# A change to a kernel

A Trainium2 kernel in Tile. Each change is traced through the code before it is run; then its result is given, and at the end why.

## The inputs

From the reference program:

~~~python
D_MODEL = 1024
BATCH = 1
SEQ = 1024
DEPTH = 2
DEC_BATCH = 8
DEC_SEQ = 1
PAST_LEN = 512
PAGE_SIZE = 128
H_A = 4
DH_A = 64
H_B = 4
DK_B = 128
DV_B = 128
H_C = 8
DH_C = 64
H_D = 4
DK_D = 64
DV_D = 128
D_FF = 4 * D_MODEL
NUM_BUCKETS = 32
MAX_DISTANCE = 128
Q_BLOCK = 128
CHUNK = 64
EPS = 1e-6
NEG = -1e30
N_EVEN = (DEPTH + 1) // 2
N_ODD = DEPTH // 2
W_A = H_A * 2 * DH_A
W_B = H_B * DV_B
W_C = H_C * DH_C
W_D = H_D * DV_D
SPLIT_EVEN = (W_A, W_A, W_A, H_B * DK_B, H_B * DK_B, W_B, W_B)
SPLIT_ODD = (W_C, W_C, W_C, H_C, H_D * DK_D, H_D * DK_D, W_D, H_D, H_D, W_D)
D_IN_EVEN = sum(SPLIT_EVEN)
D_IN_ODD = sum(SPLIT_ODD)
kernel_name = 'hybrid_diffattn_hgrn2_fox_mlstm_step'
_first_inputs = setup_inputs
_narrow_inputs = setup_inputs
~~~

The reference program's inputs, by name, type and shape:

~~~text
x_prompt: float32 [1, 1024, 1024]
x_sample: float32 [8, 1, 1024]
cache_k_a: float32 [1, 40, 128, 4, 128]
cache_v_a: float32 [1, 40, 128, 4, 128]
state_s_b: float32 [1, 8, 4, 128, 128]
cache_k_c: float32 [1, 40, 128, 8, 64]
cache_v_c: float32 [1, 40, 128, 8, 64]
cache_logf_c: float32 [1, 40, 128, 8]
state_c_d: float32 [1, 8, 4, 64, 128]
state_n_d: float32 [1, 8, 4, 64]
state_m_d: float32 [1, 8, 4]
page_table: int32 [8, 4]
norm_mix: float32 [2, 1024]
w_in_even: float32 [1, 1024, 3584]
lambda_q1: float32 [1, 64]
lambda_k1: float32 [1, 64]
lambda_q2: float32 [1, 64]
lambda_k2: float32 [1, 64]
subln_a: float32 [1, 128]
rel_bias: float32 [32, 4]
lb_param: float32 [3, 512]
gnorm_b: float32 [1, 128]
w_out_even: float32 [1, 1024, 1024]
w_in_odd: float32 [1, 1024, 3088]
b_f_c: float32 [1, 8]
b_i_d: float32 [1, 4]
b_f_d: float32 [1, 4]
gnorm_d: float32 [1, 128]
w_out_odd: float32 [1, 1024, 1024]
norm_mlp: float32 [2, 1024]
w_up: float32 [2, 1024, 4096]
w_down: float32 [2, 4096, 1024]
norm_final: float32 [1024]
~~~

## The kernel

This version passes the check below. Parts that the changes do not touch are left out, as marked.

~~~python
import math
from contextlib import ExitStack
import numpy as np
import concourse.bass as bass
import concourse.tile as tile
from concourse import mybir
from concourse._compat import with_exitstack
F32 = mybir.dt.float32
F32R = mybir.dt.float32r
BF16 = mybir.dt.bfloat16
I32 = mybir.dt.int32
AF = mybir.ActivationFunctionType
# ... lines 13 to 17 left out
T = NP + NS
TB = 344
NTB = T // TB
KC = D // 128
# ... lines 22 to 29 left out
LAG = 2
# ... lines 31 to 34 left out
class Tags:
    def __init__(self, pools, tags):
        self.pools, self.where = pools, {t: p for p, ts in zip(pools, tags) for t in ts.split()}
    def tile(self, shape, dt, name, tag=None, **kw):
        pool = self.where.get(tag or name, self.pools[-1])
        return pool.tile(shape, dt, name=name, tag=tag or name, **kw)
class Step:
    def __init__(self, tc, ctx, I, O):
        self.tc, self.nc, self.I, self.O = tc, tc.nc, I, O
# ... lines 44 to 48 left out
        self.wl = ent(tc.tile_pool(name="wl", bufs=2))
        self.A = ent(tc.tile_pool(name="A", bufs=1))
        self.dr = ent(tc.tile_pool(name="dr", bufs=1, space=bass.MemoryType.DRAM))
        cp = self.cp
        self.ident = cp.tile([128, 128], F32, name="ident")
        nc.sync.dma_start(self.ident[:], I["c_ident"])
        self.ones = cp.tile([128, 128], F32, name="ones")
        nc.gpsimd.memset(self.ones[:], 1.0)
        self.col = cp.tile([128, NCOL], F32, name="col")
        nc.sync.dma_start(self.col[:], I["cols"])
        self.eps = cp.tile([128, 1], F32, name="eps")
        nc.gpsimd.memset(self.eps[:], EPS)
        self.idb = cp.tile([128, 128], BF16, name="idb")
        nc.vector.tensor_copy(self.idb[:], self.ident[:])
        self.tri = cp.tile([128, 128], BF16, name="tri")
        self.rb = cp.tile([128, T], F32, name="rb")
        self.xs = self.dr.tile([128, KC, T], F32, name="xs")
        self.os = [self.dr.tile([8, 128, T], F32, name=f"os{i}") for i in range(2)]
    def pool(self, st, name, bufs=1, psum=False):
        kw = dict(space=bass.MemoryType.PSUM) if psum else {}
        return st.enter_context(self.tc.tile_pool(name=name, bufs=bufs, reuse_waits="tile", **kw))
    def pools(self, st, name, *tags):
        return Tags([self.pool(st, f"{name}{i}") for i in range(len(tags) + 1)], tags)
    def wsplit(self, src, kk, m=128, parts=None):
        nc = self.nc
        r = self.wr.tile([128, 8, 128], F32, name="wr")
        h, l = parts or (self.wh.tile([128, 8, 128], F32R, name="wh"), self.wl.tile([128, 8, 128], F32R, name="wl"))
        nc.sync.dma_start(r[:, :kk, :m], src)
        nc.scalar.activation(h[:, :kk, :m], r[:, :kk, :m], AF.Copy)
        nc.gpsimd.tensor_tensor(l[:, :kk, :m], r[:, :kk, :m], raw(h[:, :kk, :m]), op=ALU.subtract)
        return h, l
    def mm3(self, out, h, l, ah, al, ks, sl, m=128):
        nc = self.nc
        n, last = 0, 3 * len(ks) - 1
        for k in ks:
            for w, a in ((h, ah[k]), (h, al[k]), (l, ah[k])):
                nc.tensor.matmul(out, lhsT=w[:, k, :m], rhs=a[:, sl], start=(n == 0), stop=(n == last))
                n += 1
    def project(self, ps, src, evict, m=128, w=None):
        h, l = w or self.wsplit(src, KC, m)
        for tb in range(NTB):
            sl = slice(tb * TB, (tb + 1) * TB)
            pt = ps.tile([128, 512], F32, name="acc", tag="acc")
            self.mm3(pt[:m, :TB], h, l, self.xh, self.xl, range(KC), sl, m)
            evict(pt[:m, :TB], sl)
            yield
    def project_rms(self, ps, src, evict, rms, w=None):
        h, l = w or self.wsplit(src, KC)
        pts = []
        for tb in range(NTB):
            pts.append(ps.tile([128, 512], F32, name="acc", tag="acc"))
            self.mm3(pts[tb][:, :TB], h, l, self.xh, self.xl, range(KC), slice(tb * TB, (tb + 1) * TB))
# ... lines 101 to 109 stand in the diff
        nc.sync.dma_start(dst, z[:])
    def now(self, gen):
        for _ in gen:
            pass
    def tick(self, n=1.0):
        for k in ("fill", "back"):
            rate, gens = getattr(self, k)
            credit = self.credit.get(k, 0.0) + rate * n
            while credit >= 1 and gens:
                try:
                    if next(gens[0]) == "wait":
                        break
                    credit -= 1
# ... lines 123 to 131 stand in the diff
        m = dst.shape[0]
        def ev(p, sl):
            if scale is None:
                nc.vector.tensor_tensor(dst[:, sl], p, rb[:m, sl], op=ALU.mult)
            else:
                nc.vector.scalar_tensor_tensor(dst[:, sl], p, scale, rb[:m, sl], op0=ALU.mult, op1=ALU.mult)
        return ev
    def gain(self, x, n, gcol, hi, lo):
        nc = self.nc
        g = self.col[:, gcol + n:gcol + n + 1]
        for sl in [slice(tb * TB, (tb + 1) * TB) for tb in range(NTB)] if n == KC - 1 else [slice(0, T)]:
            nc.scalar.activation(hi[:, sl], x[:, sl], AF.Copy, scale=g)
            nc.vector.scalar_tensor_tensor(lo[:, sl], x[:, sl], g, raw(hi[:, sl]), op0=ALU.mult, op1=ALU.subtract)
    def sumsq(self, pool, x, n, tags=(("sq", 1), ("ld", 2))):
        nc = self.nc
        if n == 0:
            self.sq = pool.tile([128, T], F32, name="sq", tag=tags[0][0], bufs=tags[0][1])
            nc.scalar.activation(self.sq[:], x, AF.Square)
        else:
            t = pool.tile([128, T], F32, name="sqt", tag=tags[1][0], bufs=tags[1][1])
            nc.scalar.activation(t[:], x, AF.Square)
            nc.vector.tensor_tensor(self.sq[:], self.sq[:], t[:], op=ALU.add)
    def rms(self, pool, ps, sq=None, t0=0, n=T):
        nc = self.nc
        sq = self.sq if sq is None else sq
        full, rest = divmod(n, 128)
        pt = ps.tile([128, 512], F32, name="acc", tag="acc")
        for c in range(full + 1):
            w = min(128, n - 128 * c)
            nc.tensor.matmul(pt[:w, c:c + 1], lhsT=sq[:, 128 * c:128 * c + w], rhs=self.ones[:, 0:1], start=True, stop=True)
        v = pool.tile([128, 9], F32, name="rv", tag="rv")
        nc.gpsimd.memset(v[:], 1.0)
        for w, cs in ((128, slice(0, full)), (rest, slice(full, full + 1))):
            nc.vector.tensor_scalar(v[:w, cs], pt[:w, cs], 1.0 / D, EPS, op0=ALU.mult, op1=ALU.add)
        h = pool.tile([128, 9], F32, name="rp", tag="rp")
        nc.gpsimd.memset(h[:], -0.5)
        nc.gpsimd.tensor_tensor(v[:, :full + 1], v[:, :full + 1], h[:, :full + 1], op=ALU.pow)
        for g in range(0, full + 1, 4):
            pt = ps.tile([128, 512], F32, name="acc", tag="acc")
            for j, c in enumerate(range(g, min(g + 4, full + 1))):
                w = min(128, n - 128 * c)
                d = pool.tile([128, 128], F32, name="rd", tag="rd", bufs=2)
                nc.vector.tensor_scalar(d[:, :w], self.ident[:, :w], v[:, c:c + 1], None, op0=ALU.mult)
                nc.tensor.matmul(pt[:, 128 * j:128 * j + w], lhsT=self.ones[:], rhs=d[:, :w], start=True, stop=True)
            w = min(512, n - 128 * g)
            nc.scalar.copy(self.rb[:, t0 + 128 * g:t0 + 128 * g + w], pt[:, :w])
    def head_norm(self, sm, po, pm, dst, gcol, gate, n, eps=None, thr=None):
        nc = self.nc
        sq = sm.tile([128, 512], F32, name="hsq", tag="hsq")
        nc.scalar.activation(sq[:, :n], po, AF.Square)
        ms = pm.tile([128, 512], F32, name="hms", tag="m")
        nc.tensor.matmul(ms[:, :n], lhsT=self.ones[:], rhs=sq[:, :n], start=True, stop=True)
        rs = sm.tile([128, 512], F32, name="hrs", tag="hrs")
        nc.scalar.activation(rs[:, :n], ms[:, :n], AF.Ln, scale=1.0 / 128, bias=self.eps[:] if eps is None else eps)
        nc.scalar.activation(rs[:, :n], rs[:, :n], AF.Exp, scale=-0.5)
        if thr is not None:
            nc.vector.scalar_tensor_tensor(rs[:, :n], ms[:, :n], thr, rs[:, :n], op0=ALU.is_le, op1=ALU.mult)
        if gate is None:
            nc.vector.scalar_tensor_tensor(dst, po, gcol, rs[:, :n], op0=ALU.mult, op1=ALU.mult)
        else:
            nc.vector.scalar_tensor_tensor(rs[:, :n], po, gcol, rs[:, :n], op0=ALU.mult, op1=ALU.mult)
            nc.gpsimd.tensor_tensor(dst, rs[:, :n], gate, op=ALU.mult)
    def hgrn_gates(self, ph, ps, pr, first):
        nc, I = self.nc, self.I
# ... lines 196 to 209 left out
        for h in range(4):
            z = ph.tile([128, T], F32, name="z", tag="z", bufs=2)
            if h:
                self.now(self.project(ps, I["w_in_e"][16 + h], self.scaled(z)))
            else:
                self.project_rms(ps, None, self.scaled(z), lambda: self.rms(ph, pr), w=first)
# ... lines 216 to 219 left out
        for h in range(4):
            z = ph.tile([128, T], F32, name="z", tag="z", bufs=2)
            self.now(self.project(ps, I["w_in_e"][24 + h], self.scaled(z)))
# ... lines 223 to 232 left out
    def hgrn_unit(self, h, u, ph, ps):
        nc, I, O = self.nc, self.I, self.O
# ... lines 235 to 238 left out
        f, q, it = t512("hf", 4), t512("hq", 6), t512("hi", 2)
        nc.sync.dma_start(f[:], self.fS[h, :, us])
        nc.sync.dma_start(q[:], self.qbS[h, :, us])
        nc.sync.dma_start(it[:], self.ibS[h, :, us])
        k = t512("hk", 5)
        nc.scalar.activation(k[:], f[:], AF.Copy, scale=-1.0, bias=1.0)
        yield
        ir = ph.tile([128, nch, 128], F32, name="hir", tag="hir", bufs=6)
        pt = ps.tile([128, 512], F32, name="pm", tag="m")
# ... lines 248 to 250 left out
        AT = ph.tile([128, nch, 128], F32, name="hA", tag="hA", bufs=6)
        pt = ps.tile([128, 512], F32, name="pm", tag="m")
# ... lines 253 to 257 left out
        yield
        pe, pes = f[:], ph.tile([128, N], F32, name="hpe", tag="hpe", bufs=5)
        used = 0
        for li, hh in enumerate(LEVELS):
            nb = N // (2 * hh)
            v = lambda ap: ap.rearrange("p (n t) -> p n t", t=2 * hh)
            Q, K = v(q[:]), v(k[:])
            pt = ps.tile([128, 512], F32, name="pm", tag="m")
            for c in range(nch):
                n0 = c * 64 // hh
                nc.tensor.matmul(pt[:, 64 * c:64 * c + 64].rearrange("p (n t) -> p n t", t=hh), lhsT=k[:, 128 * c:128 * c + 128],
                                 rhs=Q[:, n0:n0 + 64 // hh, hh:], start=True, stop=True)
            dst = AT[:].rearrange("p c (n t) -> p c n t", t=2 * hh)[:, :, :, hh:]
            msk = self.lmask[:, li, :].rearrange("p (n t) -> p n t", t=hh).unsqueeze(1).to_broadcast([128, nch, 64 // hh, hh])
            nc.vector.copy_predicated(dst, msk, pt[:, :64 * nch].rearrange("p (c n t) -> p c n t", c=nch, t=hh))
            p2 = pe.rearrange("p (n r) -> p n r", r=2)
            nc.vector.tensor_tensor(Q[:, :, hh:], Q[:, :, hh:], p2[:, :, 0:1].to_broadcast([128, nb, hh]), op=ALU.mult)
            nc.gpsimd.tensor_tensor(K[:, :, :hh], K[:, :, :hh], p2[:, :, 1:2].to_broadcast([128, nb, hh]), op=ALU.mult)
            nxt = pes[:, used:used + nb]
            nc.vector.tensor_tensor(nxt, p2[:, :, 0], p2[:, :, 1], op=ALU.mult)
            pe, used = nxt, used + nb
            yield
        kr = ph.tile([128, nch, 128], F32, name="hkr", tag="hkr", bufs=2)
        pt = ps.tile([128, 512], F32, name="pm", tag="m")
        for c in range(nch):
            nc.tensor.transpose(pt[:, 128 * c:128 * c + 128], k[:, 128 * c:128 * c + 128], self.ident[:])
        nc.scalar.copy(kr[:].rearrange("p c t -> p (c t)"), pt[:])
        gt = t512("hg", 2)
        nc.sync.dma_start(gt[:], self.gS[h, :, us])
        yield
        S = ph.tile([128, nch - 1, 128], F32, name="hS", tag="hS", bufs=3)
        end = ph.tile([128, 128], F32, name="hE", tag="hE", bufs=4)
        pt = ps.tile([128, 512], F32, name="pm", tag="m")
        for c in range(nch):
            nc.tensor.matmul(pt[:, 128 * c:128 * c + 128], lhsT=kr[:, c, :], rhs=ir[:, c, :], start=True, stop=True)
        prev = [self.hS[h][:] if u else None] + [S[:, c, :] for c in range(nch - 1)] + [end[:]]
        for c in range(nch):
            if prev[c] is None:
                nc.vector.tensor_copy(prev[1], pt[:, 0:128])
            else:
                nc.vector.scalar_tensor_tensor(prev[c + 1], prev[c], pe[:, c:c + 1], pt[:, 128 * c:128 * c + 128], op0=ALU.mult, op1=ALU.add)
        self.hS[h] = end
        if u:
            nc.sync.dma_start(O["psb"][h], end[:])
        yield
        po = ps.tile([128, 512], F32, name="pm", tag="m")
        for c in range(nch):
            o = po[:, 128 * c:128 * c + 128]
            nc.tensor.matmul(o, lhsT=ir[:, c, :], rhs=AT[:, c, :], start=True, stop=prev[c] is None)
            if prev[c] is not None:
                nc.tensor.matmul(o, lhsT=prev[c], rhs=q[:, 128 * c:128 * c + 128], start=False, stop=True)
        ot = ph.tile([128, 512], F32, name="ho", tag="ho", bufs=2)
# ... lines 310 to 319 stand in the diff
                    next(g)
                except StopIteration:
                    live.remove(g)
                self.tick()
            step += 1
    def hgrn_sample(self, ph, ps):
        nc, I, O = self.nc, self.I, self.O
        for t, src in ((self.qb_s, self.qbS), (self.ib_s, self.ibS), (self.fb_s, self.fS), (self.gb_s, self.gS)):
            nc.sync.dma_start(t[:].rearrange("p (h b) -> p h b", b=NS), src[:, :, NP:].rearrange("h p b -> p h b"))
        pt = ps.tile([128, 512], F32, name="pm", tag="m")
        nc.tensor.transpose(pt[:32, :128], self.ib_s[:], self.ident[:])
        ri = ph.tile([32, 128], F32, name="ri", tag="row32", bufs=2)
        nc.scalar.copy(ri[:], pt[:32, :128])
        irow = self.dr.tile([4, 8, 128], F32, name="irow")
        nc.sync.dma_start(irow[:].rearrange("h b v -> (h b) v"), ri[:])
        ks = ph.tile([128, 32], F32, name="hks", tag="hks")
        nc.vector.tensor_scalar(ks[:], self.fb_s[:], -1.0, 1.0, op0=ALU.mult, op1=ALU.add)
# ... lines 337 to 343 stand in the diff
            bc = lambda t: hb(t[:])[:, :, b:b + 1].to_broadcast([128, 4, 128])
            nc.gpsimd.tensor_tensor(S[:], S[:], bc(self.fb_s), op=ALU.mult)
            nc.gpsimd.tensor_tensor(ib[:], ib[:], bc(ks), op=ALU.mult)
            nc.vector.tensor_tensor(S[:], S[:], ib[:], op=ALU.add)
            nc.sync.dma_start(O["ssb"][b].rearrange("h k v -> k h v"), S[:])
            for h in range(4):
                j = 8 * h + b
                nc.tensor.matmul(po[:, j:j + 1], lhsT=S[:, h, :], rhs=self.qb_s[:, j:j + 1], start=True, stop=True)
            yield
        ot = ph.tile([128, 32], F32, name="dO", tag="dO", bufs=2)
        self.head_norm(ph, po[:, :32], ps, ot[:], self.col[:, C_GB:C_GB + 1], self.gb_s[:], 32)
        nc.sync.dma_start(self.os[0][4:8][:, :, NP:].rearrange("h p b -> p h b"), hb(ot[:]))
    def diff_project(self, pool, ps, j):
# ... lines 357 to 365 stand in the diff
        nc.sync.dma_start(lam[:], I["lam"].unsqueeze(0).to_broadcast([128, 2, 2, 64]))
        nc.vector.tensor_tensor(lam[:, :, 0, :], lam[:, :, 0, :], lam[:, :, 1, :], op=ALU.mult)
        lc = self.cp.tile([128, 8], F32, name="lamc")
        nc.vector.tensor_reduce(lc[:, 0:2], lam[:, :, 0, :], axis=AX.X, op=ALU.add)
        nc.scalar.activation(lc[:, 0:2], lc[:, 0:2], AF.Exp, bias=self.zero[:])
        nc.vector.tensor_tensor(lc[:, 0:1], lc[:, 0:1], lc[:, 1:2], op=ALU.subtract)
        nc.vector.tensor_scalar(lc[:, 0:1], lc[:, 0:1], LAM_INIT, None, op0=ALU.add)
        nc.vector.tensor_scalar(lc[:, 1:2], lc[:, 0:1], -1.0, 1.0, op0=ALU.mult, op1=ALU.max)
        nc.vector.tensor_tensor(lc[:, 1:2], lc[:, 1:2], lc[:, 0:1], op=ALU.max)
        nc.vector.reciprocal(lc[:, 2:3], lc[:, 1:2])
        nc.vector.scalar_tensor_tensor(lc[:, 3:4], lc[:, 0:1], -1.0, lc[:, 2:3], op0=ALU.mult, op1=ALU.mult)
        nc.vector.tensor_scalar(lc[:, 4:5], lc[:, 2:3], lc[:, 2:3], EPS, op0=ALU.mult, op1=ALU.mult)
        nc.vector.tensor_scalar(lc[:, 4:5], lc[:, 4:5], LN_MIN, None, op0=ALU.max)
        nc.vector.tensor_scalar(lc[:, 5:6], lc[:, 2:3], lc[:, 2:3], FMAX, op0=ALU.mult, op1=ALU.mult)
        nc.vector.tensor_scalar(lc[:, 6:7], self.col[:, C_SUB:C_SUB + 1], 1.0 - LAM_INIT, None, op0=ALU.mult)
        self.lc = lc
        tab = ph.tile([32, 4], F32, name="tab")
        nc.sync.dma_start(tab[:], I["rel_bias"])
        oh = ph.tile([32, 384], F32, name="oh", tag="dk", bufs=3)
        nc.sync.dma_start(oh[:], I["c_oh"])
        self.tab = tab
        bd = self.dr.tile([4, 128, 384], F32, name="bd")
        self.bias = ph.tile([128, 4, 256], F32, name="bias")
        for h in range(4):
            tb = ph.tile([32, 128], F32, name="tb", tag="dq", bufs=2)
            nc.gpsimd.tensor_copy(tb[:], tab[:, h:h + 1].to_broadcast([32, 128]))
            pt = ps.tile([128, 512], F32, name="pm", tag="m")
            nc.tensor.matmul(pt[:, :384], lhsT=tb[:], rhs=oh[:], start=True, stop=True)
            bt = ph.tile([128, 384], F32, name="bt", tag="dk", bufs=3)
            nc.scalar.copy(bt[:, :256], pt[:, :256])
            nc.gpsimd.memset(bt[:, 256:], -NEG)
            nc.sync.dma_start(bd[h], bt[:])
            f = bd[h].rearrange("p w -> (p w)")
            nc.sync.dma_start(self.bias[:, h, :], f[127:127 + 383 * 128].rearrange("(p w) -> p w", w=383)[:, :256])
    def qk_parts(self, hd, q, k, K2, m=0, fox=None, Q2=None):
        nc = self.nc
        qd = hd.tile([128, NP], F32, name="qd", tag="ld", bufs=2)
        kd = hd.tile([128, NP], F32, name="kd", tag="ld", bufs=2)
        for t, s in ((qd, q), (kd, k)):
            nc.sync.dma_start(t[0:64, :], s)
            nc.sync.dma_start(t[64:128, :], s)
        Q1 = hd.tile([128, NP], F32R, name="Q1", tag="Q1", bufs=2)
        K1 = hd.tile([128, NP], F32R, name="K1", tag="K1", bufs=2)
        nc.scalar.activation(Q1[:], qd[:], AF.Copy, scale=-0.125)
        nc.scalar.activation(K1[:], kd[:], AF.Copy)
        hi, lo = slice(64 * m, 64 * m + 64), slice(64 - 64 * m, 128 - 64 * m)
        nc.gpsimd.tensor_tensor(K2[hi, :], kd[hi, :], raw(K1[hi, :]), op=ALU.subtract)
        if fox is None:
            q2, k2 = Q1[hi], K2[hi]
        else:
            nc.scalar.activation(Q2[0:64, :], qd[0:64, :], AF.Copy, scale=-0.125)
            nc.sync.dma_start(raw(K2[64:66, :]), fox)
# ... lines 418 to 420 left out
    def scores(self, S, parts, i, mask=False):
# ... lines 422 to 425 left out
        for n0 in range(0, L, 512):
            cs = slice(n0, min(n0 + 512, L))
            nc.tensor.matmul(S[:, cs], lhsT=Q1[:, qs], rhs=K1[:, cs], start=True, stop=False)
            if mask and cs.stop == L:
                nc.tensor.matmul(S[:, L - 128:L], lhsT=self.idb[:], rhs=self.tri[:], start=False, stop=False)
            nc.tensor.matmul(S[:, cs], lhsT=q2[:, qs], rhs=k2[:, cs], start=False, stop=True)
        return L
    def softmax(self, sm, S, L, e, st):
        nc = self.nc
        nc.vector.tensor_reduce(st[:, 0:1], S[:, :L], axis=AX.X, op=ALU.max)
        nc.vector.tensor_scalar(st[:, 0:1], st[:, 0:1], -0.125, None, op0=ALU.mult)
        nc.scalar.activation(e[:, :L], S[:, :L], AF.Exp, bias=st[:, 0:1], scale=0.125, accum_out=st[:, 1:2])
    def soft_neg(self, S, L, e, st, bias=None):
        nc = self.nc
        w = 0 if bias is None else bias.shape[1]
        if L > w:
            nc.vector.tensor_reduce(st[:, 0:1], S[:, :L - w], axis=AX.X, op=ALU.min)
        if w:
            nc.vector.tensor_tensor_reduce(out=S[:, L - w:L], in0=S[:, L - w:L], in1=bias, op0=ALU.add, op1=ALU.min, scale=1.0,
                                           scalar=st[:, 0:1] if L > w else -NEG, accum_out=st[:, 0:1])
        nc.scalar.activation(e[:, :L], S[:, :L], AF.Exp, bias=st[:, 0:1], scale=-1.0, accum_out=st[:, 1:2])
    def split_t(self, hd, pt, n):
        nc = self.nc
        ph = hd.tile([128, 512], F32R, name="Ph", tag="Ph", bufs=2)
# ... lines 450 to 453 left out
    def prob_t(self, hd, ps, P, g, j):
        nc = self.nc
        pt = ps.tile([128, 512], F32, name="pm", tag="m")
# ... lines 457 to 480 left out
    def diff_values(self, h, hd, ps):
        nc = self.nc
        vt = hd.tile([128, NP], F32, name="vt", tag="ld", bufs=2)
# ... lines 484 to 486 left out
        for c0 in (0, 4):
            pt = ps.tile([128, 512], F32, name="pm", tag="m")
# ... lines 489 to 494 left out
    def diff_head(self, h, hd, ps, pS, parts, nxt):
        nc = self.nc
        after = None
        for g in range(4):
# ... lines 499 to 501 left out
            for i in (2 * g, 2 * g + 1):
                st = hd.tile([128, 2, 2], F32, name="st", tag="st", bufs=4)
                es = []
                for m in range(2):
                    S = pS.tile([128, NP], F32, name="S", tag="S")
                    L = self.scores(S, parts[m], i)
                    w = min(L, 256)
                    e = hd.tile([128, NP], F32, name="e", tag="e", bufs=5)
                    self.soft_neg(S, L, e, st[:, m, :], self.bias[:, h, 256 - w:])
# ... lines 511 to 517 left out
                nc.scalar.activation(es[1][:, :L], es[1][:, :L], AF.Copy, scale=rl[:, 1:2])
# ... lines 519 to 532 left out
        nc, I = self.nc, self.I
# ... lines 534 to 536 left out
    def gather(self, dst, pool, b, j):
# ... lines 538 to 540 left out
        if self.last_gather is None:
# ... lines 542 to 545 left out
        self.last_gather = nc.sync.dma_start(dst, pool[bass.ds(page, 1), :, :].rearrange("o p f -> (o p) f")).ins
    def rows_to_dram(self, ph, ps, src, name):
        nc = self.nc
        pt = ps.tile([128, 512], F32, name="pm", tag="m")
        nc.tensor.transpose(pt[:32, :128], src, self.ident[:])
# ... lines 551 to 555 left out
    def page_scores(self, ph, cache, qrow, sc):
        nc = self.nc
        for b in range(NS):
            qb = ph.tile([128, 512], F32, name="dq", tag="dq", bufs=2)
            nc.sync.dma_start(qb[:].rearrange("p (h d) -> p h d", h=4), qrow(b))
            for j in range(PAGES):
                kt = ph.tile([128, 512], F32, name="dk", tag="dk", bufs=3)
# ... lines 563 to 565 left out
                yield
    def page_values(self, ph, cache, pB, ov):
        nc = self.nc
        for b in range(NS):
            for j in range(PAGES):
# ... lines 571 to 573 left out
                vt = ph.tile([128, 512], F32, name="dk", tag="dk", bufs=3)
# ... lines 575 to 579 left out
                yield
    def diff_sample(self, ph, ps, pS):
        nc, I, O = self.nc, self.I, self.O
# ... lines 583 to 585 left out
        yield from self.page_scores(ph, I["cache_k_a"], lambda b: qd[b].unsqueeze(0).to_broadcast([128, 4, 128]),
# ... lines 587 to 595 left out
        ohd = ph.tile([32, 513], F32, name="ohd", tag="dk", bufs=3)
        nc.sync.dma_start(ohd[:], I["c_ohd"])
        S = pS.tile([128, NP], F32, name="S", tag="S")
        nc.tensor.matmul(S[:64, 0:512], lhsT=t2, rhs=ohd[:, 0:512], start=True, stop=False)
        for j in range(PAGES):
            nc.tensor.matmul(S[:64, 128 * j:128 * j + 128], lhsT=sc[:, j, :], rhs=self.ident[:], start=False, stop=(j == PAGES - 1))
        nc.tensor.matmul(S[:64, 512:513], lhsT=t2, rhs=ohd[:, 512:513], start=True, stop=False)
        nc.tensor.matmul(S[:64, 512:513], lhsT=pr[:], rhs=self.ones[:, 0:1], start=False, stop=True)
        e = ph.tile([64, 513], F32, name="de", tag="dk", bufs=3)
        st = ph.tile([64, 2], F32, name="dst", tag="dst")
        self.softmax(ph, S[:64], 513, e, st)
# ... lines 607 to 610 left out
        p2 = ph.tile([32, 513], F32, name="dp", tag="dk", bufs=3)
# ... lines 612 to 621 left out
        yield from self.page_values(ph, I["cache_v_a"], pB, lambda j, b: o4[:, j, :, b])
        o = self.sample_out(ph, ov, pself[:].to_broadcast([128, 32]), self.va_s)
        po = ps.tile([128, 512], F32, name="pm", tag="m")
# ... lines 625 to 642 left out
        nc, I, O = self.nc, self.I, self.O
# ... lines 644 to 682 left out
    def fox_project(self, pool, ps, j):
        i, h = divmod(j, 4)
        return self.project_to(pool, ps, self.I["w_in_o"][j], (self.qS, self.O["kc"], self.O["vc"])[i][128 * h:128 * h + 128],
                               keep=(self.qc_s, self.kc_s, self.vc_s)[i][:, 8 * h:8 * h + 8])
    def mlstm_project(self, pool, ps, j):
        return self.project_to(pool, ps, self.I["w_in_o"][j], self.mS[j - 12], scale=0.125 if j in (14, 15) else None)
    def mlstm_rows(self, ph, ps, ig, lf):
        nc, I, O = self.nc, self.I, self.O
# ... lines 691 to 698 left out
        nc.vector.tensor_tensor_scan(b[:], self.smask[:4, :], lf[:, :NP], 0.0, op0=ALU.mult, op1=ALU.add)
# ... lines 700 to 713 left out
        pt = ps.tile([128, 512], F32, name="acc", tag="acc")
# ... lines 715 to 720 left out
        nc.scalar.activation(em[:], p3[:, :, 32:36], AF.Exp, scale=-1.0)
# ... lines 722 to 738 left out
    def mlstm_prompt(self, ph, ps, rows, qkv):
        nc, I, O = self.nc, self.I, self.O
# ... lines 741 to 747 left out
        for i in range(2):
            for c0 in (0, 4):
                cs = slice(128 * c0, 128 * c0 + 512)
                pt = ps.tile([128, 512], F32, name="pm", tag="m")
# ... lines 752 to 755 left out
        self.staggered([self.mlstm_chunk(c, ph, ps, rows, A, qw, wc, q, k, v) for c in range(NCH)], 3)
        for i in range(2):
            nc.sync.dma_start(O["pcd"][:, i, :], self.mC[NCH - 1][:, i, :])
    def mlstm_chunk(self, c, ph, ps, rows, A, qw, wc, q, k, v):
# ... lines 760 to 766 left out
        pw = ps.tile([128, 512], F32, name="pm", tag="m")
# ... lines 768 to 773 left out
        yield
        pv = ps.tile([128, 512], F32, name="pm", tag="m")
# ... lines 776 to 780 left out
        pk = ps.tile([128, 512], F32, name="pm", tag="m")
# ... lines 782 to 785 left out
        yield
        P = ph.tile([128, 4, 128], F32, name="mP", tag="mP", bufs=4)
        for r in range(2):
            pq = ps.tile([128, 512], F32, name="pm", tag="m")
# ... lines 790 to 793 left out
        yield
        C = self.mC[c - 1] if c else None
        pc = ps.tile([128, 512], F32, name="pm", tag="m")
# ... lines 797 to 806 left out
        yield
        pn = [ps.tile([128, 512], F32, name="pm", tag="m") for _ in range(2)]
# ... lines 809 to 814 left out
        st = ph.tile([128, 4, 4], F32, name="mst", tag="mst", bufs=4)
# ... lines 816 to 824 left out
        yield
# ... lines 826 to 829 left out
        nc.scalar.activation(rr, rr, AF.Exp, scale=-0.5)
# ... lines 831 to 834 left out
        yield
        pt = ps.tile([128, 512], F32, name="pm", tag="m")
# ... lines 837 to 841 left out
    def mlstm_sample(self, ph, ps, qkv):
        nc, I, O = self.nc, self.I, self.O
# ... lines 844 to 855 left out
        pt = ps.tile([128, 512], F32, name="pm", tag="m")
# ... lines 857 to 874 left out
        po = [ps.tile([128, 512], F32, name="pm", tag="m") for _ in range(2)]
        for b in range(NS):
# ... lines 877 to 890 left out
            yield
# ... lines 892 to 901 left out
        p2 = ps.tile([128, 512], F32, name="pm", tag="m")
# ... lines 903 to 912 left out
    def fox_values(self, i, hd, ps):
        nc = self.nc
        vt = hd.tile([128, NP], F32, name="vt", tag="ld", bufs=2)
        nc.sync.dma_start(vt[:], self.O["vc"][128 * i:128 * i + 128, :NP])
        VV = [hd.tile([128, NCH, 128], F32R, name=f"VV{r}", tag="VV", bufs=3) for r in range(2)]
        for c0 in (0, 4):
            pt = ps.tile([128, 512], F32, name="pm", tag="m")
# ... lines 920 to 927 left out
    def fox_head(self, h, hd, ps, pS, parts, VV, nxt):
        nc = self.nc
        i, r = divmod(h, 2)
        for g in range(4):
# ... lines 932 to 936 left out
            for qi in (2 * g, 2 * g + 1):
                st = hd.tile([128, 2], F32, name="st", tag="st", bufs=4)
                S = pS.tile([128, NP], F32, name="S", tag="S")
                L = self.scores(S, parts, qi, mask=True)
                e = hd.tile([128, NP], F32, name="e", tag="e", bufs=4)
                self.soft_neg(S, L, e, st)
                self.tick(L / NP)
                nc.vector.reciprocal(st[:, 1:2], st[:, 1:2])
                if r:
                    nc.scalar.activation(e[:, :L], e[:, :L], AF.Copy, scale=st[:, 1:2])
# ... lines 947 to 963 left out
    def fox_sample(self, ph, ps, pS):
        nc, I, O = self.nc, self.I, self.O
# ... lines 966 to 968 left out
        yield from self.page_scores(ph, I["cache_k_c"], lambda b: qd[b].unsqueeze(0).to_broadcast([128, 4, 128]), lambda j, b: s4[:, j, :, b])
# ... lines 970 to 988 left out
        S = pS.tile([128, NP], F32, name="S", tag="S")
        nc.tensor.matmul(S[:64, 0:512], lhsT=lfe[:].rearrange("p h b -> p (h b)"), rhs=k8[:8, :], start=True, stop=False)
        for j in range(1, PAGES):
            nc.tensor.matmul(S[:64, 0:128 * j], lhsT=lg[:, j, :], rhs=k8[:, 0:128 * j], start=False, stop=False)
        for j in range(PAGES):
            js = slice(128 * j, 128 * j + 128)
            nc.tensor.matmul(S[:64, js], lhsT=lg[:, j, :], rhs=sfx[:], start=False, stop=False)
            nc.tensor.matmul(S[:64, js], lhsT=sc[:, j, :], rhs=self.ident[:], start=False, stop=(j == PAGES - 1))
        nc.tensor.matmul(S[:64, 512:513], lhsT=pr[:], rhs=self.ones[:, 0:1], start=True, stop=True)
        e = ph.tile([64, 513], F32, name="de", tag="dk", bufs=3)
        st = ph.tile([64, 2], F32, name="dst", tag="dst")
        self.softmax(ph, S[:64], 513, e, st)
# ... lines 1001 to 1012 left out
        yield from self.page_values(ph, I["cache_v_c"], pB, lambda j, b: o4[:, j, :, b])
# ... lines 1014 to 1016 left out
    def load_parts(self, pool, src, hi, lo, tag="ld", bufs=2):
        nc = self.nc
        t = pool.tile([128, T], F32, name="ol", tag=tag, bufs=bufs)
        t = t[:, :src.shape[1]]
        nc.sync.dma_start(t, src)
        nc.scalar.activation(hi, t, AF.Copy)
        nc.vector.tensor_tensor(lo, t, raw(hi), op=ALU.subtract)
    def out_part(self, ps, w, oh, ol, blocks, xsrc=None, done=None):
        nc = self.nc
        for n in range(KC):
            if xsrc is not None:
# ... lines 1028 to 1030 left out
            for o, t0, m in blocks:
                x = self.x[n][:, t0:t0 + m]
                pt = ps.tile([128, 512], F32, name="acc", tag="acc")
                self.mm3(pt[:, :m], h, l, oh, ol, range(4), slice(o, o + m))
                nc.vector.tensor_tensor(x, pt[:, :m], x, op=ALU.add)
                yield
            if done is not None:
                done(n)
    def mlp(self, layer, mp, ps, pr, xl):
        nc, I, O = self.nc, self.I, self.O
        self.xl = xl
        last = layer == 1
        for cc in range(8):
            uh, ul = [], []
            for n in range(4):
# ... lines 1046 to 1053 left out
                for tb in range(NTB):
                    sl = slice(tb * TB, (tb + 1) * TB)
                    pt = ps.tile([128, 512], F32, name="acc", tag="acc")
# ... lines 1057 to 1072 left out
            for n in range(KC):
# ... lines 1074 to 1076 left out
                for tb in range(NTB):
                    sl = slice(tb * TB, (tb + 1) * TB)
                    pt = ps.tile([128, 512], F32, name="acc", tag="acc")
# ... lines 1080 to 1090 left out
    def finish(self, mp, ps, pr, uh, ul, wd):
        nc, I, O = self.nc, self.I, self.O
        for n in range(4, KC):
            wd.append(self.down_parts(mp, n, f"xl{n}", 1))
        for tb in range(NTB):
            sl = slice(tb * TB, (tb + 1) * TB)
            sq = mp.tile([128, TB], F32, name="fsq", tag="t", bufs=3)
            for n in range(KC):
                pt = ps.tile([128, 512], F32, name="acc", tag="acc")
# ... lines 1100 to 1116 left out
    def out_a(self, layer, hd, ps, xsrc, tag=()):
        oh = [self.A.tile([128, T], F32R, name=f"oh{k}", tag=f"A{k}") for k in range(4)]
        ol = [self.A.tile([128, T], F32R, name=f"ol{k}", tag=f"A{4 + k}") for k in range(4)]
        for k in range(4):
            self.load_parts(hd, self.os[layer][k], oh[k][:], ol[k][:], *tag)
        self.x = [None] * KC
        self.half_done = 0
        yield from self.out_part(ps, self.I["w_out"][layer, 0], oh, ol, [(tb * TB, tb * TB, TB) for tb in range(NTB)], xsrc=xsrc)
    def out_b(self, layer, hd, ps, tag=()):
        while self.half_done < 4:
            yield "wait"
        o = [self.A.tile([128, 2, 512], F32R, name=f"ob{k}", tag=f"A{k}") for k in range(4)]
        for k in range(4):
            self.load_parts(hd, self.os[layer][4 + k][:, :512], o[k][:, 0, :], o[k][:, 1, :], *tag)
        yield from self.out_part(ps, self.I["w_out"][layer, 1], [t[:, 0, :] for t in o], [t[:, 1, :] for t in o], [(0, 0, 512)])
    def mix_end(self, layer, mp, ps):
        xh, xl = [], []
        def done(n):
            xh.append(self.A.tile([128, T], F32R, name=f"xh{n}", tag=f"A{n}"))
            xl.append(mp.tile([128, T], F32R, name=f"xl{n}", tag=f"xl{n}"))
            self.gain(self.x[n][:], n, C_MLP + 8 * layer, xh[n], xl[n])
            self.sumsq(mp, self.x[n][:], n)
        n = T - 512
        oh = [mp.tile([128, T], F32R, name="uh", tag="uh", bufs=5) for _ in range(4)]
        ol = [mp.tile([128, T], F32R, name="ul", tag="ul", bufs=5) for _ in range(4)]
        for k in range(4):
            self.load_parts(mp, self.os[layer][4 + k][:, 512:], oh[k][:, :n], ol[k][:, :n])
        self.now(self.out_part(ps, self.I["w_out"][layer, 1], oh, ol, [(0, 512, n // 2), (n // 2, 512 + n // 2, n // 2)], done=done))
        self.xh = xh
        return xl
    def run(self, stop=None):
        nc, I, O = self.nc, self.I, self.O
        self.load_pages()
        self.qS = self.dr.tile([512, T], F32, name="qS")
        names = "qb_s ib_s fb_s gb_s qa_s ka_s va_s qc_s kc_s vc_s".split()
        for n in names:
            setattr(self, n, self.cp.tile([128, 32], F32, name=n))
        tri = self.cp.tile([128, 128], F32, name="trif")
        nc.sync.dma_start(tri[:], I["c_tri"])
        nc.vector.tensor_copy(self.tri[:], tri[:])
        for n in ("qbS", "ibS"):
            setattr(self, n, self.dr.tile([4, 128, T], F32, name=n))
        self.mS = self.dr.tile([8, 128, T], F32, name="mS")
        self.credit = {}
        with ExitStack() as st:
            ph, acc, pr = self.pools(st, "ph0", "lv hb hqe"), self.pool(st, "acc0", 6, True), self.pool(st, "rms", 2, True)
            self.xh, self.xl = [], []
            first = self.wsplit(I["w_in_e"][16], KC)
            for n in range(KC):
                x = ph.tile([128, T], F32, name="x0", tag="lv", bufs=4)
                nc.sync.dma_start(x[:], I["x"][:, n, :])
                self.xh.append(self.A.tile([128, T], F32R, name=f"xh{n}", tag=f"A{n}"))
                self.xl.append(self.A.tile([128, T], F32R, name=f"xl{n}", tag=f"A{8 + n}"))
                self.gain(x[:], n, C_MIX, self.xh[n], self.xl[n])
                self.sumsq(ph, x[:], n, (("hb", 2), ("hqe", 2)))
            self.hgrn_gates(ph, acc, pr, first)
            for j in (0, 4, 8):
                self.now(self.diff_project(ph, acc, j))
        with ExitStack() as st:
            pS, pm, acc = self.pool(st, "pS1", 2, True), self.pool(st, "pm1", 2, True), self.pool(st, "acc1", 1, True)
            hd = self.pools(st, "hd0", "z ld dp dk dq row32 sc ov pr tr pse oso dst", "Q1 K1 K2 bias st rl")
            self.diff_consts(hd, pm)
            qkv = [self.diff_project(hd, acc, j) for h in (1, 2, 3) for j in (h, 4 + h, 8 + h)]
            self.fill, self.back = (3.2, qkv), (0, [])
# ... lines 1181 to 1187 stand in the diff
            for h in range(4):
                parts = self.diff_head(h, hd, pm, pS, parts, lambda: nxt(h + 1))
            self.drain("fill")
# ... lines 1191 to 1204 stand in the diff
            mp, ps, pr = self.pools(st, "mp0", " ".join(f"xl{n}" for n in range(KC)), "uh ul ld"), self.pool(st, "acc2", 6, True), self.pool(st, "rms0", 2, True)
            xl = self.mix_end(0, mp, ps)
            self.mlp(0, mp, ps, pr, xl)
        with ExitStack() as st:
            ph, acc, pr = self.pool(st, "ph1"), self.pool(st, "acc3", 6, True), self.pool(st, "rms2", 2, True)
            self.rec_consts(ph)
            ig, lf = self.odd_gates(ph, acc, pr)
            for j in (0, 4, 8):
                self.now(self.fox_project(ph, acc, j))
            rows = self.mlstm_rows(ph, acc, ig, lf)
        with ExitStack() as st:
            pS, pm, acc = self.pool(st, "pS4", 2, True), self.pool(st, "pm4", 2, True), self.pool(st, "acc4", 1, True)
            hd = self.pools(st, "hd1", "z ld dp dk dq row32 sc lg sfx ov pr lfe pse oso dst lgg", "Q1 K1 K2 Q20 Q21 st")
            qkv = [self.fox_project(hd, acc, j) for h in (1, 2, 3) for j in (h, 4 + h, 8 + h)]
            self.fill, self.back = (3.2, qkv), (0, [])
            self.Q2 = [hd.tile([128, NP], F32R, name=f"Q2{r}") for r in range(2)]
            for r in range(2):
                nc.gpsimd.memset(raw(self.Q2[r][64:66, :]), 1.0)
            def nxt(h):
                if h == 2:
                    self.drain("fill")
                    self.fill = (24 / 26, [self.mlstm_project(hd, acc, j) for j in range(12, 20)])
                    self.back = (66 / 24, [self.fox_sample(hd, pm, pS)])
                return self.fox_parts(h, hd) if h < 8 else None
            parts, VV = self.fox_parts(0, hd), None
            for h in range(8):
                parts, VV = self.fox_head(h, hd, pm, pS, parts, VV, lambda: nxt(h + 1))
            self.drain("fill")
            self.drain("back")
        with ExitStack() as st:
            pm, acc = self.pool(st, "pm7", 6, True), self.pool(st, "acc7", 2, True)
            ph = self.pools(st, "ph3", "sel triT triTf mq0 mq1 mk0 mk1 mA mwi", "qw0 qw1 wc mvt mW mvr mkw mP")
            tf = ph.tile([128, 128], F32, name="triTf")
            nc.sync.dma_start(tf[:], I["c_triT"])
            self.triT = ph.tile([128, 512], BF16, name="triT")
            nc.vector.tensor_copy(self.triT[:].rearrange("p (h t) -> p h t", h=4), tf[:].unsqueeze(1).to_broadcast([128, 4, 128]))
            qkv = self.mlstm_load(ph)
            self.fill = (32 / 54, [self.out_a(1, ph, acc, self.xs), self.out_b(1, ph, acc)])
            self.back = (10 / 48, [self.mlstm_sample(ph, pm, qkv)])
            self.mlstm_prompt(ph, pm, rows, qkv)
            self.drain("fill")
            self.drain("back")
        with ExitStack() as st:
            mp, ps, pr = self.pools(st, "mp1", " ".join(f"xl{n}" for n in range(KC)), "uh ul ld"), self.pool(st, "acc5", 6, True), self.pool(st, "rms1", 2, True)
            xl = self.mix_end(1, mp, ps)
            self.mlp(1, mp, ps, pr, xl)
    def rec_consts(self, ph):
        nc = self.nc
        self.smask = ph.tile([128, NP], BF16, name="smask")
        nc.gpsimd.memset(self.smask[:], 1.0)
        nc.gpsimd.memset(self.smask[:].rearrange("p (c t) -> p c t", t=128)[:, :, 0:1], 0.0)
# ... lines 1256 to 1291 left out
def _arrays(i):
# ... lines 1293 to 1295 left out
    a["w_in_e"] = _pack(i["w_in_even"][0], 128)
# ... lines 1297 to 1341 left out
def kernel(**inputs):
    import concourse.bacc as _bacc
    from concourse.bass_utils import run_bass_kernel_spmd as _run
    arrays = _arrays({k: np.asarray(v) for k, v in inputs.items()})
    nc = _bacc.Bacc("TRN2", target_bir_lowering=False, num_devices=1)
    I = {k: nc.dram_tensor(f"in_{k}", v.shape, mybir.dt.from_np(v.dtype), kind="ExternalInput").ap() for k, v in arrays.items()}
# ... lines 1348 to 1352 left out
~~~

## The check

Each version is built for the chip and then run in the instruction-level simulator with its race detector on. The run must end, and the outputs must be finite and agree with the reference within bounds. A version can fail by a data race, a semaphore race, a deadlock, NaN or inf, wrong values, a read of memory that it has not written, or a refusal by the build. The simulator fills memory that was never written with NaN and refuses most reads of bytes that still belong to an earlier tile. Tile gives a tile its slot at its first write; tiles of one tag take their slots in the order in which the code first writes them, while other ready work may be reordered; a deadlock over slots is found when the kernel is built.

## Change 1, to the kernel above

~~~diff
--- before.py
+++ after.py
@@ -101,9 +101,9 @@
         rms()
         for tb in range(NTB):
             evict(pts[tb][:, :TB], slice(tb * TB, (tb + 1) * TB))
-    def project_to(self, pool, ps, src, dst, scale=None, keep=None, done=None):
-        nc = self.nc
-        z = pool.tile([128, T], F32, name="z", tag="z", bufs=2)
+    def project_to(self, pool, ps, src, dst, scale=None, keep=None, tag="z"):
+        nc = self.nc
+        z = pool.tile([128, T], F32, name="z", tag=tag, bufs=2)
         yield from self.project(ps, src, self.scaled(z, scale))
         if keep is not None:
             nc.gpsimd.tensor_copy(keep, z[:, NP:])
@@ -123,9 +123,13 @@
                 except StopIteration:
                     gens.pop(0)
             self.credit[k] = credit if gens else 0.0
-    def drain(self, k, upto=None):
+    def behind(self, first, gen):
+        while first in self.fill[1]:
+            yield "wait"
+        yield from gen
+    def drain(self, k, upto="all"):
         gens = getattr(self, k)[1]
-        while gens and (upto is None or upto in gens):
+        while gens and (upto == "all" or upto in gens):
             self.now(gens.pop(0))
     def scaled(self, dst, scale=None):
         nc, rb = self.nc, self.rb
@@ -310,10 +314,11 @@
         self.head_norm(ph, po[:], ps, ot[:], self.col[:, C_GB:C_GB + 1], gt[:], 512)
         nc.sync.dma_start(self.os[0][4 + h][:, us], ot[:])
         self.half_done += u == 0
-    def staggered(self, units, lag):
+    def staggered(self, units, lag, needs=None):
         live, step = [], 0
         while units or live:
             if units and step % lag == 0:
+                self.drain("fill", (needs or {}).get(step // lag))
                 live.append(units.pop(0))
             for g in list(live):
                 try:
@@ -337,7 +342,7 @@
         po = ps.tile([128, 512], F32, name="pm", tag="m")
         hb = lambda ap: ap.rearrange("p (h b) -> p h b", b=8)
         for b in range(NS):
-            S = ph.tile([128, 4, 128], F32, name="dS", tag="dk", bufs=3)
+            S = ph.tile([128, 4, 128], F32, name="dS", tag="dk", bufs=2)
             nc.sync.dma_start(S[:], I["state_s_b"][b].rearrange("h k v -> k h v"))
             ib = ph.tile([128, 4, 128], F32, name="dI", tag="dq", bufs=2)
             nc.sync.dma_start(ib[:], irow[:, b, :].unsqueeze(0).to_broadcast([128, 4, 128]))
@@ -357,9 +362,9 @@
         i, h = divmod(j, 4)
         return self.project_to(pool, ps, self.I["w_in_e"][j], (self.qS, self.O["ka"], self.O["va"])[i][128 * h:128 * h + 128],
                                keep=(self.qa_s, self.ka_s, self.va_s)[i][:, 8 * h:8 * h + 8])
-    def hgrn_project(self, pool, ps, j):
+    def hgrn_project(self, pool, ps, j, tag="z"):
         i, h = divmod(j - 12, 8)
-        return self.project_to(pool, ps, self.I["w_in_e"][j], (self.qbS, self.ibS)[i][h], scale=None if i else 128 ** -0.5)
+        return self.project_to(pool, ps, self.I["w_in_e"][j], (self.qbS, self.ibS)[i][h], scale=None if i else 128 ** -0.5, tag=tag)
     def diff_consts(self, ph, ps):
         nc, I = self.nc, self.I
         lam = ph.tile([128, 2, 2, 64], F32, name="lam", tag="ho", bufs=2)
@@ -1181,7 +1186,7 @@
             def nxt(h):
                 if h == 1:
                     self.drain("fill")
-                    self.fill = (24 / 26, [self.hgrn_project(hd, acc, j) for g in range(4) for j in (12 + g, 20 + g)])
+                    self.fill = (12 / 26, [self.hgrn_project(hd, acc, j) for g in range(2) for j in (12 + g, 20 + g)])
                     self.back = (66 / 24, [self.diff_sample(hd, pm, pS)])
                 return self.diff_parts(h, hd) if h < 4 else None
             parts = self.diff_parts(0, hd)
@@ -1191,14 +1196,15 @@
             self.drain("back")
         with ExitStack() as st:
             pm, acc = self.pool(st, "pm6", 6, True), self.pool(st, "acc6", 2, True)
-            ph = self.pools(st, "ph2", "hf hq hi hk lmask smask", "hir hpe hA hE hS hkr")
-            self.rec_consts(ph)
+            ph = self.pools(st, "ph2", "hf hq hi hk lmask", "hir hpe hA hE hS hkr")
             self.lmask = ph.tile([128, 7, 64], I32, name="lmask")
             nc.sync.dma_start(self.lmask[:], I["c_lmask"])
-            self.fill = (32 / 96, [self.out_a(0, ph, acc, I["x"], ("ld", 1)), self.out_b(0, ph, acc, ("ld", 1))])
-            self.back = (8 / 84, [self.hgrn_sample(ph, pm)])
+            late = [self.hgrn_project(ph, acc, j, "ld") for g in (2, 3) for j in (12 + g, 20 + g)]
+            self.fill = (44 / 96, late + [self.out_a(0, ph, acc, I["x"]), self.out_b(0, ph, acc)])
+            self.back = (8 / 60, [self.behind(late[-1], self.hgrn_sample(ph, pm))])
             self.hS = {}
-            self.staggered([self.hgrn_unit(h, u, ph, pm) for h0 in (0, 2) for u in range(2) for h in (h0, h0 + 1)], LAG)
+            units = [self.hgrn_unit(h, u, ph, pm) for h0 in (0, 2) for u in range(2) for h in (h0, h0 + 1)]
+            self.staggered(units, LAG, {4: late[-1]})
             self.drain("fill")
             self.drain("back")
         with ExitStack() as st:
~~~

### Trace

1. Hunks in order.
   - `project_to`: `done` is replaced by `tag="z"`, which names the [128, T] SBUF tile's tag, bufs=2.
   - New `behind`; `drain` takes the sentinel `"all"`, and `None` now drains nothing.
   - `staggered` gains `needs` and calls `drain("fill", ...)` before each unit starts.
   - `hgrn_sample`: tag `dk` goes from 3 to 2 bufs.
   - `hgrn_project` passes `tag` on.
   - The diff phase fills only g = 0, 1, at rate 12/26.
   - The hgrn phase: `rec_consts` and `smask` are dropped; four late projections use tag `ld`; `out_a` and `out_b` use the default `ld`, 2 bufs; the back generator is wrapped; needs is `{4: late[-1]}`.

2. `drain` callers. Plain `drain("fill")` and `drain("back")` get `"all"`, so everything is popped, as before. `staggered` passes `(needs or {}).get(step // lag)`. For a unit without an entry this is None, and `None in gens` is False, so nothing drains. The mlstm call passes no needs and gets `{}`. No printed caller of `project_to` uses `done`. Closed.

3. Which projections are late? g = 2 gives j = 14, 22; g = 3 gives 15, 23. `divmod(j - 12, 8)` gives (0,2), (1,2), (0,3), (1,3), so qbS and ibS rows 2 and 3. The diff phase does 12, 20, 13, 21, rows 0 and 1. Each row is written exactly once, with the scale still `128 ** -0.5` for i = 0.

4. Are qbS[2] and ibS[2] written before they are read? Units in order are (0,u0), (1,u0), (0,u1), (1,u1), (2,u0), (3,u0), (2,u1), (3,u1). LAG = 2, so unit n starts at step 2n and `step // lag` equals n. Unit 4 starts at step 8.
   - Live counts for steps 0 to 7 are 1,1,2,2,3,3,4,4: 20 ticks. Fill credit is 20 × 44/96 = 9.17, so nine of the twelve projection yields (4 generators × NTB = 1032/344 = 3) have run, apart from a leftover fraction.
   - At step 8, `while gens and (... upto in gens): self.now(gens.pop(0))` finishes late[2], whose trailing `dma_start(dst, z)` is still owed, and late[3].
   - Only then is unit 4 appended, and its body, being a generator's, runs at its first next.

   The stores to the DRAM tiles are therefore traced before the loads `nc.sync.dma_start(q[:], self.qbS[h, :, us])`, and Tile records that dependence. Units 0 to 3 read rows 0 and 1, stored in the diff phase by `drain("fill")`. Closed.

5. `hgrn_sample` reads `src[:, :, NP:]` of all four heads. Can it start early? `behind` yields "wait" while `first in self.fill[1]`. In `tick` a generator leaves the list only on StopIteration; in `drain` it is popped and run out before any other tick. `tick` runs fill before back. When `behind` passes, late[-1] has traced its store. `tick` breaks on "wait" without spending credit, so no endless loop exists. The saved credit, about 20 × 8/60 = 2.7, only bunches a few sample steps. If anything remains, `drain("back")` follows `drain("fill")`, with the list empty. Closed.

6. Do xh, xl and rb still hold the layer's input when the late projections run? They sit in pool `A` (tags A0 to A15, bufs 1) and `cp`. The first printed new tenants are `oh{k}` and `ol{k}` on A0 to A7, requested inside `out_a`, a generator placed after `late` in one list; gens[0] alone advances, so its body starts after late[3] ends. The x tiles come later still, in lines 1028 to 1030, which are left out but run inside `out_part`, after `out_a` starts. `rb` is next written by `rms` in the following phases. So the reads precede every new tenant in program order.

7. `out_a` sets `self.half_done = 0` at its first next, which has moved later. Could it erase a unit's `self.half_done += u == 0`, leaving `out_b` waiting for ever inside `now`, or could the attribute be missing?
   - Printed yields in a unit: one after k, one after AT, seven levels (`lmask` has 7), one after gt, one after S: 11, so 12 nexts. 8 × 12 = 96 agrees with the rate's denominator.
   - Unit 0 starts at step 0 and ends at step 11.
   - After the drain in step 8, five units tick, adding 5 × 0.458 = 2.3 credit, so `out_a` is entered within step 8.
   - The increments come at steps 11, 13, 19 and 21 for units 0, 1, 4 and 5. The counter reaches 4.

   Had `out_a` started after step 11, unit 0's `self.half_done += u == 0` would have found the attribute missing in tracing; the margin is three steps. Closed. Its guard still matters: `out_b` loads only `[:, :512]`, the u = 0 halves, and all four are then stored.

8. Slots. `ld` now serves four z tiles, then eight `load_parts` tiles, all [128, T] F32 with bufs=2 in the same last pool of `ph2`. A z is written by three evictions and freed by its store. Its third user waits for the first's store, which depends on nothing later. `acc` has 2 banks; each evict frees one. Late work takes no `m`, `hq` or `hk` slot, so unit 4's wait on late stores cannot be circular.
   `dS` with two `dk` slots: each S is read by its store and four matmuls within its own trip, so b = 2 waits only for b = 0. `dq` already runs with 2. The `po` tile stays in one of six `m` slots, as earlier. No cycle appears.

9. Is `smask` needed in the hgrn phase? The printed hgrn code uses `lmask` and level products, without a scan. The printed `smask` reader is `mlstm_rows`, whose phase calls `rec_consts` itself. Lines 235 to 238, 248 to 250 and 253 to 257 of the unit are left out, as is whatever follows the two memsets. No printed hgrn line reads `smask`.

10. Space. Per partition: one more `ld` slot, 1032 × 4 = 4128 bytes; minus one `dk` slot, 4 × 128 × 4 = 2048; minus `smask`, 1024 × 2 = 2048. Net +32 bytes. The phase looks full: printed `ph2` tags come to roughly 112 KB, `A` to 16 × 4128 = 66048, and `wr`, `wh` and `wl` take 4096 a slot. NCOL and the bufs of `wr` and `wh` are left out, so the total cannot be formed against about 208 KiB. A growth of 32 bytes is small but not proved free.

11. Engine legality. The late projections run the same instructions as before, among them matmul to PSUM, vector eviction to SBUF and sync DMA to DRAM. `keep` is None for them, so no gpsimd copy is added. No GpSimd or DMA operand lies in PSUM, which the Trainium skill's PSUM page forbids. `late` shares `acc6` with `out_a`, sequentially; its accumulation groups each take a fresh tile from start to stop.

12. Weighing. The riskiest access is unit 4's read of qbS[2], closed by `self.drain("fill", (needs or {}).get(step // lag))`; the moved `half_done` reset is closed by the step count of 8 against 11. What remains are the 32 bytes of growth and an unseen use of `smask`, both of which would stop at the build. The forecast is a pass.

Verdict before the run: it passes the check (chance of passing: 87 in 100).

### Result

The version passed the check.

## Why change 1 passed

A near version produced NaN or inf:

~~~text
NonfiniteError: ibS_104 has 2048 nan elements, 50%
~~~

From that version to this one:

~~~diff
--- before.py
+++ after.py
@@ -124,4 +124,8 @@
                     gens.pop(0)
             self.credit[k] = credit if gens else 0.0
+    def behind(self, first, gen):
+        while first in self.fill[1]:
+            yield "wait"
+        yield from gen
     def drain(self, k, upto="all"):
         gens = getattr(self, k)[1]
@@ -1198,5 +1202,5 @@
             late = [self.hgrn_project(ph, acc, j, "ld") for g in (2, 3) for j in (12 + g, 20 + g)]
             self.fill = (44 / 96, late + [self.out_a(0, ph, acc, I["x"]), self.out_b(0, ph, acc)])
-            self.back = (8 / 84, [self.hgrn_sample(ph, pm)])
+            self.back = (8 / 60, [self.behind(late[-1], self.hgrn_sample(ph, pm))])
             self.hS = {}
             units = [self.hgrn_unit(h, u, ph, pm) for h0 in (0, 2) for u in range(2) for h in (h0, h0 + 1)]
~~~

The place that could break most easily is `hgrn_sample`, which copies all four heads with `src[:, :, NP:]` from `qbS` and `ibS`, while rows 2 and 3 are now written by the late projections in this same phase. Program order decides it: Tile orders a read after the writes traced before it, so a read traced first finds DRAM that nothing has written. This follows from the code and the message.

`behind` keeps it right. It yields "wait" `while first in self.fill[1]`, with `late[-1]` as `first`; `tick` drops that generator only after its last store has been traced, `drain` pops it first but runs it out before any other tick, and `late` is in list order, so all four stores come first.

The near version had `self.back = (8 / 84, [self.hgrn_sample(ph, pm)])`. Back credit reaches 1 at about the eleventh tick, when fill credit is about 5, so some late projections had not run. Its message, `ibS_104 has 2048 nan elements, 50%`, fits: 4 heads × 128 × 8 sample columns is 4096, and the two unwritten heads are 2048. The message names no instruction, but of the printed reads of `ibS` only this copy has 4096 elements.

The prompt's units are guarded separately by `{4: late[-1]}`, which drains what is left of the four before unit 4 is traced.

On a chip. No chip run of this version is shown, and a pass in the simulator leaves that open.

The trace in hindsight. The forecast was right. Step 5 decided it: `hgrn_sample` reads all heads, and `behind` holds it until `late[-1]` has left the list. Step 4's counts hold: 20 ticks before step 8, 9.17 credit, nine of twelve projection yields. Step 7's 96 nexts and its step-11 end hold on the printed yields. Steps 9 and 10 rested on left-out lines: another `smask` reader, and the space total behind the 32 bytes of growth. The pass settles both for the build and the simulator.

To carry over. When producers of part of a tensor move into a later phase beside its readers, check each reader's slice separately: a gate for readers of single rows does not cover one that reads every row.
